# A change to a kernel

A Trainium2 kernel in Tile. Each change is traced through the code before it is run; then its result is given, and at the end why.

## The inputs

From the reference program:

~~~python
D_MODEL = 1024
BATCH = 1
SEQ = 1024
DEPTH = 2
CHUNK = 64
Q_BLOCK = 128
A_HEADS = 8
A_HEAD_DIM = 64
A_WIDTH = A_HEADS * A_HEAD_DIM
IDX_HEADS = 8
IDX_DIM = 64
TOPK_MAX = 256
B_WIDTH = 512
B_GROUPS = 8
SHORT_CONV = 3
C_WIDTH = 512
POOL_WINDOWS = (2, 4, 8, 16)
C_GROUPS = len(POOL_WINDOWS)
C_GROUP_DIM = C_WIDTH // C_GROUPS
D_HEADS = 8
D_NOPE = 64
D_ROPE = 32
D_V = 64
Q_LORA = 384
KV_LORA = 256
ROPE_BASE = 10000.0
D_FF = 2816
FFN_CONV = 3
LN_EPS = 1e-5
RMS_EPS = 1e-6
DN_ALPHA = (2 * DEPTH) ** 0.25
DN_BETA = (8 * DEPTH) ** -0.25
NEG = -1e30
EVEN_SIZES = (A_WIDTH, A_WIDTH, A_WIDTH, IDX_HEADS * IDX_DIM, IDX_DIM, IDX_HEADS,
              B_WIDTH, B_WIDTH, B_WIDTH)
EVEN_IN = sum(EVEN_SIZES)
EVEN_OUT = A_WIDTH + B_WIDTH
ODD_SIZES = (C_WIDTH, Q_LORA, KV_LORA, D_ROPE)
ODD_IN = sum(ODD_SIZES)
ODD_OUT = C_WIDTH + D_HEADS * D_V
N_EVEN = (DEPTH + 1) // 2
N_ODD = DEPTH // 2
kernel_name = "hybrid_streaming_dsa_shortconv_pool_mla"
~~~

The reference program's inputs, by name, type and shape:

~~~text
x: float32 [1, 1024, 1024]
c: float32 [1, 1024]
ada_w: float32 [2, 1024, 6144]
ada_b: float32 [2, 6144]
ln_mix_g: float32 [2, 1024]
ln_mix_b: float32 [2, 1024]
ln_ffn_g: float32 [2, 1024]
ln_ffn_b: float32 [2, 1024]
ev_w_in: float32 [1, 1024, 3656]
ev_conv_w: float32 [1, 3, 512]
ev_w_out: float32 [1, 1024, 1024]
od_w_in: float32 [1, 1024, 1184]
pool_w: float32 [1, 4, 128, 128]
pool_scale: float32 [1, 512]
q_norm_g: float32 [1, 384]
w_uq: float32 [1, 384, 768]
kv_norm_g: float32 [1, 256]
w_ukv: float32 [1, 256, 1024]
od_w_out: float32 [1, 1024, 1024]
ffn_w_up: float32 [2, 1024, 5632]
ffn_conv_w: float32 [2, 3, 5632]
ffn_w_down: float32 [2, 2816, 1024]
~~~

## The kernel

This version passes the check below. Parts that the changes do not touch are left out, as marked.

~~~python
import numpy as np
from contextlib import ExitStack
import concourse.bass as bass
import concourse.tile as tile
from concourse import mybir
from concourse._compat import with_exitstack
F32 = mybir.dt.float32
F32R = mybir.dt.float32r
I32 = mybir.dt.int32
BF16 = mybir.dt.bfloat16
AF = mybir.ActivationFunctionType
ALU = mybir.AluOpType
AX = mybir.AxisListType
PSUM = bass.MemoryType.PSUM
P = 128
D = 1024
S = 1024
KD = D // P
HALF = 512
DEPTH = 2
D_FF = 2816
NPAIR = D_FF // P
GRP = NPAIR // 2
ALPHA = (2 * DEPTH) ** 0.25
LN_EPS = 1e-5
RMS_EPS = 1e-6
TOPK = 256
BIG = 1e30
LOWEST = -3e38
NEGMASK = -float(2 ** 100)
NH = 8
AHEAD = 600
def _tiles(w, cols):
    w = np.asarray(w)
    k = w.shape[0] // P
    return np.ascontiguousarray(
        w[:, cols].reshape(k, P, -1).transpose(1, 0, 2).reshape(P, -1)
    )
def _chan(v):
    v = np.asarray(v)
    return np.ascontiguousarray(v.reshape(-1, P).T)
# ... lines 42 to 171 left out
def trunk(ctx, tc, t, out):
    nc = tc.nc
    V, A, G, T = nc.vector, nc.scalar, nc.gpsimd, nc.tensor
    def pool(name, bufs=1, side="left", space=None):
        if space is not None:
            return tc.tile_pool(name=name, bufs=bufs, space=space, reuse_waits="tile")
        return tc.tile_pool(name=name, bufs=bufs, side=side, reuse_waits="tile")
    cpool = ctx.enter_context(pool("const"))
    wpool = ctx.enter_context(pool("w", bufs=3))
    mm = ctx.enter_context(pool("mm", bufs=4, space=PSUM))
    dram = ctx.enter_context(tc.tile_pool(name="dram", bufs=1, space=bass.MemoryType.DRAM))
    ctx.enter_context(tc.manual_schedule(engines={mybir.EngineType.PE}))
    clock = [0.0]
    later = []
    def spend(us):
        clock[0] += us
    def defer(delay, fn):
        later.append((clock[0] + delay, len(later), fn))
        later.sort(key=lambda e: e[0])
    def tick():
        while later and later[0][0] <= clock[0]:
            later.pop(0)[2]()
    def drain():
        while later:
            later.pop(0)[2]()
    def load(dst, src, eng=None):
        (eng or nc.sync).dma_start(dst, src)
    def const(name, shape, dt=F32, src=None):
        c = cpool.tile(shape, dt, name=name)
        load(c, t[src or name])
        return c
    def bank(name):
        return mm.tile([P, HALF], F32, tag="mm", name=name)
    aux = [None]
    def bank2(name):
        return aux[0].tile([P, S], F32, tag="s", name=name)
    def bank_aux(name):
        return aux[0].tile([P, HALF], F32, tag="aux", name=name)
    def half(hf):
        return slice(hf * HALF, (hf + 1) * HALF)
    def split(hi, lo, src, lo_eng="dve"):
        A.copy(hi, src)
        (V if lo_eng == "dve" else G).tensor_tensor(lo, src, hi.bitcast(F32), ALU.subtract)
    def fetch(src, name):
        raw = wpool.tile([P, 1024], F32, tag="raw", name=f"raw_{name}", bufs=2)
        load(raw[:, : src.shape[-1]], src)
        return raw
    def divide(raw, n, name, lo_eng="dve"):
        hi = wpool.tile([P, 1024], F32R, tag="whi", name=f"whi_{name}")
        lo = wpool.tile([P, 1024], F32R, tag="wlo", name=f"wlo_{name}")
        split(hi[:, :n], lo[:, :n], raw[:, :n], lo_eng=lo_eng)
        return hi[:, :n], lo[:, :n]
    def weights(src, name, lo_eng="dve"):
        raw = fetch(src, name)
        with tc.high_priority(offset=AHEAD):
            return divide(raw, src.shape[-1], name, lo_eng)
    def mm3(ps, w, x, start, stop):
        (wh, wl), (xh, xl) = w, x
        T.matmul(ps, lhsT=wh, rhs=xh, start=start, stop=False)
        T.matmul(ps, lhsT=wh, rhs=xl, start=False, stop=False)
        T.matmul(ps, lhsT=wl, rhs=xh, start=False, stop=stop)
        spend(3 * max(ps.shape[-1], 60) / 2400.0)
    def project(ps, w, m, xs):
        n = len(xs)
        for k in range(n):
            o = slice(k * m, (k + 1) * m)
            mm3(ps, (w[0][:, o], w[1][:, o]), xs[k], k == 0, k == n - 1)
        tick()
    ident = const("ident", [P, P], src="c_id")
    ones_d = cpool.tile([P, P], F32, name="ones_d")
    V.memset(ones_d, 1.0 / D)
    ones = cpool.tile([P, 2], F32, name="ones")
    V.memset(ones, 1.0)
    ones_r = cpool.tile([P, 2], F32R, name="ones_r")
    V.tensor_copy(ones_r, ones)
    cT = const("cT", [P, KD])
    ada_b = const("ada_b", [P, 96])
    ln = const("ln", [P, 8 * DEPTH * 4])
    cond = cpool.tile([P, KD], F32, name="cond")
    A.activation(cond, cT, AF.Silu)
    eps_ln = cpool.tile([P, 1], F32, name="eps_ln")
    V.memset(eps_ln, LN_EPS)
    eps_rms = cpool.tile([P, 1], F32, name="eps_rms")
    V.memset(eps_rms, RMS_EPS)
    mod = [cpool.tile([P, 6, KD], F32, name=f"mod{l}") for l in range(DEPTH)]
    def columns(hi, lo, n):
        ps = bank("cs")
        for j in range(n):
            for x in (hi, lo):
                T.matmul(
                    ps[:, 2 * j : 2 * j + 2],
                    lhsT=x[:, j * P : (j + 1) * P],
                    rhs=ones_r,
                    start=x is hi,
                    stop=x is lo,
                )
        spend(0.06 * n)
        return ps[:, : 2 * n].rearrange("p (a b) -> p a b", b=2)[:, :, 0]
    def set_mod(l, part, c0, c1, ps):
        o = l * 48 + part * 8
        m_ = mod[l][:, part, c0:c1]
        V.tensor_tensor(m_, ps, ada_b[:, o + c0 : o + c1], ALU.add)
        if part % 3:
            V.tensor_scalar(m_, m_, 1.0, None, ALU.add)
    def modulation(tp, l, part, c, delay, bufs=1):
        acc = tp.tile([P, HALF], F32, tag="mod_acc", name="mod_acc", bufs=bufs)
        for k in range(KD):
            raw = tp.tile([P, HALF + 2], F32, tag="u", name="mod_raw", bufs=3 * bufs)[:, :HALF]
            load(raw, t["ada_w"][l, part, c, k])
            if k == 0:
                V.tensor_scalar(acc, raw, cond[:, 0:1], None, ALU.mult)
            else:
                V.scalar_tensor_tensor(acc, raw, cond[:, k : k + 1], acc, ALU.mult, ALU.add)
        hi = tp.tile([P, HALF], F32R, tag="mod_hi", name="mod_hi", bufs=bufs)
        lo = tp.tile([P, HALF], F32R, tag="mod_lo", name="mod_lo", bufs=bufs)
        split(hi, lo, acc)
        defer(delay, lambda: set_mod(l, part, 4 * c, 4 * c + 4, columns(hi, lo, 4)))
    def lnp(which, l):
        o = (which * DEPTH + l) * 8
        return ln[:, o : o + 8]
    def affine(name, l, mix, ml, mp):
        g, b = (lnp(0, l), lnp(1, l)) if mix else (lnp(2, l), lnp(3, l))
        f = cpool.tile([P, 4, KD], F32, name=name)
        V.tensor_scalar(f[:, 0], g, ALPHA, None, ALU.mult)
        V.tensor_scalar(f[:, 1], b, ALPHA, None, ALU.mult)
        V.tensor_tensor(f[:, 2], g, mod[ml][:, mp + 1], ALU.mult)
        V.tensor_tensor(f[:, 3], b, mod[ml][:, mp + 1], ALU.mult)
        V.tensor_tensor(f[:, 3], f[:, 3], mod[ml][:, mp], ALU.add)
        return f
    xa_dram = dram.tile([2, KD, P, HALF], F32, name="xa_dram")
    class Stream:
        def __init__(self, name, norm=True):
            self.s = ExitStack()
            hp = self.s.enter_context(pool(f"h_{name}", side="right"))
            self.t = [hp.tile([P, 2, KD, HALF], F32R, name=f"h_{name}_{i}") for i in range(2)]
            if norm:
                self.r = self.s.enter_context(pool(f"r_{name}", bufs=10, side="right"))
                self.tmp = self.s.enter_context(pool(f"ln_{name}", bufs=2, side="right"))
        def xs(self, hf):
            return [(self.t[hf][:, 0, k], self.t[hf][:, 1, k]) for k in range(KD)]
        def close(self):
            self.s.close()
    class Norm:
        def __init__(self, st, hf, gate, first=False):
            self.st, self.hf, self.gate, self.first = st, hf, gate, first
            self.r = [None] * KD
            self.acc = st.tmp.tile([P, HALF], F32, tag="acc", name="ln_acc")
        def residual(self, dt, ps):
            xa = self.st.tmp.tile([P, HALF], F32, tag="xa", name="xa")
            if self.first:
                load(xa, t["xT"][dt, :, half(self.hf)])
                G.tensor_scalar(xa, xa, ALPHA, 0.0, ALU.mult, ALU.add)
            else:
                load(xa, xa_dram[self.hf, dt])
            self.r[dt] = self.st.r.tile([P, HALF], F32, tag="r", name="r")
            self.gated(dt, ps, xa)
        def more(self, dt, ps):
            self.gated(dt, ps, self.r[dt])
        def gated(self, dt, ps, x):
            with tc.high_priority(offset=AHEAD):
                V.scalar_tensor_tensor(
                    self.r[dt], ps, self.gate[:, dt : dt + 1], x, ALU.mult, ALU.add
                )
        def add(self, dt):
            if dt == 1:
                G.tensor_tensor(self.acc, self.r[0], self.r[1], ALU.add)
            elif dt > 1:
                G.tensor_tensor(self.acc, self.acc, self.r[dt], ALU.add)
        def finish(self, f, h, dst=None, after=None):
            self.f, self.h, self.dst, self.after = f, h, dst, after
            defer(3.0, self.mean)
        def mean(self):
            r, tmp = self.r, self.st.tmp
            mean = bank_aux("ln_mean")
            T.matmul(mean, lhsT=ones_d, rhs=self.acc, start=True, stop=True)
            spend(0.85)
            acc = [tmp.tile([P, HALF], F32, tag=f"sq{e}", name="ln_sq", bufs=1) for e in range(2)]
            for dt in range(KD):
                V.tensor_tensor(r[dt], r[dt], mean, ALU.subtract)
                e = dt % 2
                if dt < 2:
                    A.activation(acc[e], r[dt], AF.Square)
                else:
                    sq = tmp.tile([P, HALF], F32, tag="sq", name="sq")
                    A.activation(sq, r[dt], AF.Square)
                    (G if e else V).tensor_tensor(acc[e], acc[e], sq, ALU.add)
            self.sq = acc
            defer(9.0, self.var)
        def var(self):
            r, tmp, f, hf = self.r, self.st.tmp, self.f, self.hf
            var = bank_aux("ln_var")
            for e in range(2):
                T.matmul(var, lhsT=ones_d, rhs=self.sq[e], start=e == 0, stop=e == 1)
            spend(1.7)
            rstd = tmp.tile([P, HALF], F32, tag="acc", name="rstd")
            A.activation(rstd, var, AF.Sqrt, bias=eps_ln)
            V.reciprocal(rstd, rstd)
            for dt in range(KD):
                V.tensor_tensor(r[dt], r[dt], rstd, ALU.mult)
                xo = tmp.tile([P, HALF], F32, tag="xo", name="xo")
                A.activation(
                    xo, r[dt], AF.Identity, bias=f[:, 1, dt : dt + 1], scale=f[:, 0, dt : dt + 1]
                )
                if self.h is None:
                    load(self.dst[dt, :, half(hf)], xo)
                    continue
                load(xa_dram[hf, dt], xo)
                h32 = tmp.tile([P, HALF], F32, tag="h32", name="h32")
                G.tensor_scalar(
                    h32, r[dt], f[:, 2, dt : dt + 1], f[:, 3, dt : dt + 1], ALU.mult, ALU.add
                )
                split(self.h.t[hf][:, 0, dt], self.h.t[hf][:, 1, dt], h32)
            if self.after is not None:
                self.after()
    class Early:
        def __init__(self, wsrc, k0, gate, first, ysplit, pool):
            self.pool = pool
            self.wsrc, self.k0, self.gate, self.first, self.ysplit = wsrc, k0, gate, first, ysplit
            self.steps = [(0, dt) for dt in range(KD)]
            self.loaded, self.ready = [], []
        def fetch(self):
            if not self.steps:
                return
            hf, dt = self.steps.pop(0)
            raw = self.pool.tile([P, 1024], F32, tag="raw", name=f"raw_{self.wsrc}_e", bufs=2)
            load(raw[:, :HALF], t[self.wsrc][dt][:, self.k0 * P : (self.k0 + 4) * P])
            load(raw[:, HALF:], t["xT"][dt, :, half(hf)] if self.first else xa_dram[hf, dt])
            self.loaded.append((hf, dt, raw))
        def prepare(self):
            if not self.loaded:
                return
            hf, dt, raw = self.loaded.pop(0)
            hi = wpool.tile([P, 1024], F32R, tag="whi", name=f"whi_{self.wsrc}_e")
            lo = wpool.tile([P, 1024], F32R, tag="wlo", name=f"wlo_{self.wsrc}_e")
            split(hi[:, :HALF], lo[:, :HALF], raw[:, :HALF])
            if self.first:
                G.tensor_scalar(raw[:, HALF:], raw[:, HALF:], ALPHA, 0.0, ALU.mult, ALU.add)
            self.ready.append((hf, dt, raw, hi, lo))
        def product(self):
            if self.ready:
                hf, dt, raw, hi, lo = self.ready[0]
                self.ps = bank("early")
                project(self.ps, (hi, lo), P, self.xs)
        def store(self):
            if self.ready:
                hf, dt, raw, hi, lo = self.ready.pop(0)
                xa, ps = raw[:, HALF:], self.ps
                V.scalar_tensor_tensor(xa, ps, self.gate[:, dt : dt + 1], xa, ALU.mult, ALU.add)
                load(xa_dram[hf, dt], xa)
# ... lines 421 to 436 left out
    def out_proj(st, wsrc, k0, ysplit, gate, f, first):
        for hf in range(2):
            ks = range(8) if hf else range(k0, k0 + 4)
            xs = ysplit(hf, ks)
            nm = Norm(st, hf, gate, first and hf)
            for dt in range(KD):
                src = t[wsrc][dt][:, ks[0] * P : (ks[-1] + 1) * P]
                w = weights(src, f"{wsrc}_{hf}_{dt}", lo_eng="pool" if hf else "dve")
                ps = bank("oproj")
                project(ps, w, P, xs)
# ... lines 447 to 449 left out
    def ffn(l, st, gate, f, dst, between=None):
        with ExitStack() as s:
            tmp = s.enter_context(pool(f"ffn_tmp{l}", bufs=2))
            gp = s.enter_context(pool(f"ffn_g{l}"))
            taps = gp.tile([P, 2 * NPAIR, 3], F32, name=f"taps{l}")
            load(taps, t["ffn_conv"][l])
            halo = gp.tile([P, 2 * NPAIR, 2], F32, name=f"halo{l}")
            V.memset(halo, 0.0)
            for hf in range(2):
                xs = st.xs(hf)
                nm = None
                for grp in range(2):
                    g = gp.tile([P, 2, GRP, HALF], F32R, tag="g", name=f"g_{l}_{hf}_{grp}")
                    for j in range(GRP):
                        pr = grp * GRP + j
                        uc = []
                        for c in (pr, NPAIR + pr):
# ... lines 467 to 469 left out
                            u = tmp.tile([P, HALF + 2], F32, tag="u", name="u", bufs=3)
# ... lines 471 to 474 left out
                            y = tmp.tile([P, HALF], F32, tag=f"cv{len(uc)}", name="cv")
# ... lines 476 to 483 left out
                        V.tensor_tensor(val, val, gt, ALU.mult)
                        split(g[:, 0, j], g[:, 1, j], val)
                        if between is not None:
                            between(tmp, hf, grp, j)
# ... lines 488 to 490 left out
                    for dt in range(KD):
# ... lines 492 to 495 left out
                        for k in range(GRP):
                            w, o = (wa, k) if k < 6 else (wb, k - 6)
                            o = slice(o * P, (o + 1) * P)
                            mm3(ps, (w[0][:, o], w[1][:, o]), gx[k], k == 0, k == GRP - 1)
                        if grp == 0:
                            nm.residual(dt, ps)
                        else:
                            nm.more(dt, ps)
                            nm.add(dt)
                        tick()
                nm.finish(f(), None if dst is not None else st, dst)
    class Unit:
        def __init__(self, tmp, psum, i, scores_fn, peak_fn, weigh_fn, v_fn, out_fn):
            self.tmp, self.psum, self.i, self.w = tmp, psum, i, (i + 1) * P
            self.scores_fn, self.peak_fn, self.weigh_fn = scores_fn, peak_fn, weigh_fn
            self.v_fn, self.out_fn = v_fn, out_fn
        def scores(self):
            n = S if self.i >= 4 else HALF
            self.ps = self.psum.tile([P, n], F32, tag=f"s{n}", name="s", bufs=1)
            self.scores_fn(self.ps)
        def peak(self):
            tmp = self.tmp
            if self.i >= 4:
                self.pr = tmp.tile([P, S], F32, tag="prb", name="prb", bufs=2)
            else:
                self.pr = tmp.tile([P, HALF], F32, tag="prs", name="prs", bufs=2)
            self.mx = tmp.tile([P, 1], F32, tag="mx", name="mx", bufs=4)
            self.peak_fn(self.ps[:, : self.w], self.pr[:, : self.w], self.mx)
        def weigh(self):
            self.ss = self.tmp.tile([P, 1], F32, tag="ss", name="ss", bufs=4)
            self.weigh_fn(self.ps[:, : self.w], self.pr[:, : self.w], self.mx, self.ss)
        def invert(self):
            self.rs = self.tmp.tile([P, 1], F32, tag="rs", name="rs", bufs=4)
            V.reciprocal(self.rs, self.ss)
        def normalise(self):
            pr = self.pr[:, : self.w]
            G.tensor_scalar(pr, pr, self.rs, 0.0, ALU.mult, ALU.add)
        def transpose(self):
            self.pt = []
            for c in range(0, self.i + 1, 4):
                m = min(4, self.i + 1 - c)
                pt = bank("pt")
                for j in range(m):
                    T.transpose(
                        pt[:, j * P : (j + 1) * P], self.pr[:, (c + j) * P : (c + j + 1) * P], ident
                    )
                spend(0.11 * m)
                self.pt.append(pt[:, : m * P])
        def evacuate(self):
            for c, pt in enumerate(self.pt):
                n = pt.shape[-1]
                ph = self.tmp.tile([P, HALF], F32R, tag="ph", name="ph", bufs=3)
                pl = self.tmp.tile([P, HALF], F32R, tag="pl", name="pl", bufs=3)
                split(ph[:, :n], pl[:, :n], pt)
                self.pt[c] = (ph, pl)
        def values(self):
            self.yps = self.psum.tile([P, P], F32, tag="y", name="yps", bufs=1)
            vh, vl = self.v_fn()
            for j in range(self.i + 1):
                ph, pl = self.pt[j // 4]
                o = slice((j % 4) * P, (j % 4) * P + P)
                mm3(
                    self.yps[:64], (vh[:, j], vl[:, j]), (ph[:, o], pl[:, o]),
                    j == 0, j == self.i,
                )
        def put(self):
            self.out_fn(self.yps[:64])
    def pipeline(units, tasks):
        n = len(units)
        E = mybir.EngineType
# ... lines 566 to 569 left out
                def run(lag, stage):
                    if 0 <= k - lag < n:
                        getattr(units[k - lag], stage)()
# ... lines 573 to 585 left out
    def scores(ps, i, qhl, khl, rows):
        qc = slice(i * P, (i + 1) * P)
        w = (i + 1) * P
        for c in range(0, w, HALF):
            e = min(c + HALF, w)
            mm3(
                ps[:, c:e],
                (qhl[0][rows, qc], qhl[1][rows, qc]),
                (khl[0][rows, c:e], khl[1][rows, c:e]),
                True,
                True,
            )
    def stack(dst, src, c, scale=None):
        for n in range(2):
            own, rest = slice(64 * n, 64 * n + 64), slice(64 - 64 * n, 128 - 64 * n)
            A.copy(dst[n][own, c], src[own])
            V.tensor_tensor(dst[n][rest, c], src[own], dst[n][own, c].bitcast(F32), ALU.subtract)
    def scores2(ps, i, q, kh, kl, rows):
        qc = slice(i * P, (i + 1) * P)
        w = (i + 1) * P
        for c in range(0, w, HALF):
            e = min(c + HALF, w)
            T.matmul(ps[:, c:e], lhsT=q[:, qc], rhs=kh[:, c:e], start=True, stop=False)
            T.matmul(ps[:, c:e], lhsT=q[rows, qc], rhs=kl[rows, c:e], start=False, stop=True)
            spend(2 * max(e - c, 256) / 2400.0)
    auxs = ExitStack()
    aux[0] = auxs.enter_context(pool("sp", bufs=2, space=PSUM))
    ev = ExitStack()
    evp = ev.enter_context(pool("ev", side="right"))
    dd = [None, None] + [evp.tile([P, (i + 1) * P], F32, name=f"dd{i}") for i in range(2, 8)]
    dtab = evp.tile([P, S], F32, name="dtab")
    qs = evp.tile([P, 4], F32, name="qs")
    evs = ExitStack()
    evsp = evs.enter_context(pool("evs", side="right"))
    lim = evsp.tile([P, 12], F32, name="lim")
    bits = evsp.tile([P, 31, 6], I32, name="bits")
    ctap = evsp.tile([P, 4, 3], F32, name="ctap")
    h = Stream("m0", norm=False)
    ipx = ExitStack()
    ip = ipx.enter_context(pool("idx", side="right"))
    tmp = ipx.enter_context(pool("idxtmp", bufs=2, side="right"))
    start = ExitStack()
    tmp0 = start.enter_context(pool("start", bufs=3))
    kih = ip.tile([P, S], F32R, name="kih")
    kil = ip.tile([P, S], F32R, name="kil")
    wiT = ip.tile([P, S], F32, name="wiT")
    wi = ip.tile([P, 8, 8], F32, name="wi")
    qi = ip.tile([P, 8, S], F32R, name="qi")
    def start_load(k):
        raw = tmp0.tile([P, KD, 2 * P], F32, tag="ada0", name="ada0")
        load(raw, t["ada_0"][k])
        x = tmp.tile([P, S], F32, tag="rl", name="x")
        load(x, t["xT"][k], A)
        acc = tmp0.tile([P, 2 * P], F32, tag="acc0", name="acc0", bufs=2)
        V.tensor_scalar(acc, raw[:, 0], cond[:, 0:1], None, ALU.mult)
        for j in range(1, KD):
            V.scalar_tensor_tensor(acc, raw[:, j], cond[:, j : j + 1], acc, ALU.mult, ALU.add)
        hi = tmp0.tile([P, 2 * P], F32R, tag="hi0", name="hi0", bufs=2)
        lo = tmp0.tile([P, 2 * P], F32R, tag="lo0", name="lo0", bufs=2)
        split(hi, lo, acc)
        return x, hi, lo
    def start_mod(k, x, hi, lo):
        ps = columns(hi, lo, 2)
        for part in range(2):
            set_mod(0, part, k, k + 1, ps[:, part : part + 1])
        A.activation(x, x, AF.Identity, bias=mod[0][:, 0, k : k + 1], scale=mod[0][:, 1, k : k + 1])
        for hf in range(2):
            split(h.t[hf][:, 0, k], h.t[hf][:, 1, k], x[:, half(hf)])
    w_first = [None] * 3
    first = [
        (0, 72, bank2("kiwi")),
        (1, P, bank2("qi0")),
        (2, P, [bank("qi1a"), bank("qi1b")]),
    ]
    def start_products(k):
        for n, m, ps in first:
            for hf in range(2):
                d = ps[hf] if isinstance(ps, list) else ps[:m, half(hf)]
                o = slice(k * m, (k + 1) * m)
                w = w_first[n]
                mm3(
                    d, (w[0][:, o], w[1][:, o]), (h.t[hf][:, 0, k], h.t[hf][:, 1, k]),
                    k == 0, k == KD - 1,
                )
    pend = []
    for k in range(KD):
        pend.append(start_load(k))
        if k == 1:
            w_first[0] = weights(t["w_kiwi"], "kiwi", lo_eng="pool")
            w_first[1] = weights(t["w_ev"][0], "qi0", lo_eng="pool")
        if k == 3:
            w_first[2] = weights(t["w_ev"][1], "qi1", lo_eng="pool")
        if k >= 1:
            start_mod(k - 1, *pend[k - 1])
        if k >= 4:
            start_products(k - 4)
    start_mod(KD - 1, *pend[KD - 1])
    for k in range(4, 8):
        start_products(k)
    load(dtab, t["c_dist"])
    load(qs, t["c_qs"])
    load(lim, t["c_lim"])
    load(bits, t["c_bits"].rearrange("p (a b) -> p a b", b=6))
    load(ctap, t["ev_conv"])
    for hf in range(2):
        c = half(hf)
        ps = first[0][2][:, c]
        for o in (0, 64):
            A.copy(kih[o : o + 64, c], ps[0:64])
            V.tensor_tensor(
                kil[o : o + 64, c], ps[0:64], kih[o : o + 64, c].bitcast(F32), ALU.subtract
            )
        A.mul(wiT[64:72, c], ps[64:72], 8 ** -0.5 * 64 ** -0.5)
        stack((qi[:, 0], qi[:, 1]), first[1][2][:, c], c)
        stack((qi[:, 2], qi[:, 3]), first[2][2][hf], c)
    start.close()
    modx = ExitStack()
    modp = modx.enter_context(pool("modp"))
    for m in (2, 3):
        w = weights(t["w_ev"][m], f"qi{m}", lo_eng="pool")
        for hf in range(2):
            c = half(hf)
            ps = bank("qi")
            project(ps, w, P, h.xs(hf))
            stack((qi[:, 2 * m], qi[:, 2 * m + 1]), ps, c)
            modulation(modp, 0, m, hf, 10.0, bufs=2)
    ps = bank("wit")
    for i in range(8):
        T.transpose(ps[:, 8 * i : 8 * i + 8], wiT[64:72, i * P : (i + 1) * P], ident[64:72, 64:72])
    V.tensor_copy(wi, ps[:, 0:64].rearrange("p (a b) -> p a b", b=8))
    for i in range(7, 1, -1):
        w_ = (i + 1) * P
        if i > 3:
            modulation(modp, 0, 4 + i % 2, (7 - i) // 2, 10.0, bufs=2)
        for hd in range(8):
            rows = slice(64 * (hd % 2), 64 * (hd % 2) + 64)
            ps = bank2("idx_s")
            scores2(ps, i, qi[:, hd], kih, kil, rows)
            tick()
            rl = tmp.tile([P, S], F32, tag="rl", name="rl")
            A.activation(rl[:, :w_], ps[:, :w_], AF.Relu)
            wc = wi[:, i, hd : hd + 1]
            if hd == 0:
                V.tensor_scalar(dd[i], rl[:, :w_], wc, None, ALU.mult)
            else:
                V.scalar_tensor_tensor(dd[i], rl[:, :w_], wc, dd[i], ALU.mult, ALU.add)
    drain()
    modx.close()
    ipx.close()
    prj = ExitStack()
    tmp = prj.enter_context(pool("prj", bufs=1, side="right"))
    sel = ExitStack()
    tk = sel.enter_context(pool("tk", side="right"))
    eq = tk.tile([P, S], F32, name="eq")
    pre = tk.tile([P, S], F32, name="pre")
    junk = [x.bitcast(BF16)[:, o : o + S] for x in (eq, pre) for o in (0, S)]
    turn = [0]
    def count(cnt, d, w, thr, op):
        turn[0] += 1
        V.tensor_scalar(junk[turn[0] % 4][:, :w], d, thr, 0.0, op, ALU.add, accum_out=cnt)
    class Rows:
        def __init__(self, b0):
            def small(n, dt=F32):
                return tk.tile([P, 3], dt, name=f"{n}{b0}")
            self.cnt = [tk.tile([P, 1], F32, name=f"cnt{b0}_{j}") for j in range(3)]
            self.pos, self.sig, self.kk = small("pos"), small("sig"), small("kk")
            self.tau, self.cand, self.ok = small("tau", I32), small("cand", I32), small("ok", I32)
            self.all, self.xt, self.need = small("all"), small("xt"), small("need")
            self.b0 = b0
            self.blk = [(j, dd[b0 + j + 2], (b0 + j + 3) * P) for j in range(3)]
        def exclude(self, j):
            _, d, w = self.blk[j]
            V.memset(d[0:64, w - 64 : w], LOWEST)
        def gather(self):
            for j in range(3):
                V.tensor_copy(self.all[:, j : j + 1], self.cnt[j])
        def setup(self):
            b0 = self.b0
            for j, d, w in self.blk:
                self.exclude(j)
                count(self.cnt[j], d, w, 0.0, ALU.is_ge)
            self.gather()
            V.tensor_scalar(self.pos, self.all, float(TOPK), None, ALU.is_ge)
            V.tensor_scalar(self.sig, self.pos, 2.0, -1.0, ALU.mult, ALU.add)
            V.tensor_tensor(self.kk, self.pos, lim[:, 6 + b0 : 9 + b0], ALU.mult)
            V.tensor_tensor(self.kk, self.kk, lim[:, b0 : b0 + 3], ALU.add)
            for j, d, w in self.blk:
                V.tensor_scalar(d, d, self.sig[:, j : j + 1], None, ALU.mult)
                self.exclude(j)
            V.memset(self.tau, 0)
        def propose(self, bit):
            b = bits[:, bit, self.b0 : self.b0 + 3]
            return [lambda: V.tensor_tensor(self.cand, self.tau, b, ALU.bitwise_or)]
        def counts(self):
            c = self.cand.bitcast(F32)
            return [
                lambda j=j, d=d, w=w: count(self.cnt[j], d, w, c[:, j : j + 1], ALU.is_ge)
                for j, d, w in self.blk
            ]
        def decide(self):
            return [
                lambda j=j: V.tensor_tensor(
                    self.ok[:, j : j + 1], self.cnt[j], self.kk[:, j : j + 1], ALU.is_ge
                )
                for j in range(3)
            ] + [lambda: V.copy_predicated(self.tau, self.ok, self.cand)]
        def result(self):
            V.tensor_tensor(self.xt, self.tau.bitcast(F32), self.sig, ALU.mult)
            for j, d, w in self.blk:
                V.tensor_scalar(d, d, self.sig[:, j : j + 1], None, ALU.mult)
                self.exclude(j)
                count(self.cnt[j], d, w, self.xt[:, j : j + 1], ALU.is_gt)
            self.gather()
            V.tensor_scalar(self.need, self.all, -1.0, float(TOPK), ALU.mult, ALU.add)
        def mask(self):
            for j, d, w in self.blk:
                x1 = self.xt[:, j : j + 1]
                V.tensor_scalar(eq[:, :w], d, x1, None, ALU.is_equal)
                V.tensor_tensor_scan(pre[:, :w], eq[:, :w], eq[:, :w], 0.0, ALU.add, ALU.bypass)
                V.scalar_tensor_tensor(
                    eq[:, :w], pre[:, :w], self.need[:, j : j + 1], eq[:, :w], ALU.is_le, ALU.mult
                )
                V.scalar_tensor_tensor(d, d, x1, eq[:, :w], ALU.is_gt, ALU.add)
                V.tensor_scalar(d, d, BIG, -BIG, ALU.mult, ALU.add)
                V.tensor_tensor(d, d, dtab[:, S - w :], ALU.add)
    with tc.manual_schedule(engines={mybir.EngineType.DVE}):
        rows_ = [Rows(0), Rows(3)]
        for r in rows_:
            r.setup()
        other = []
        for step in range(31):
            for r in rows_:
                todo = r.counts()
                if step == 0:
# ... lines 820 to 826 left out
                while other:
                    other.pop(0)()
                other = r.decide() + (r.propose(29 - step) if step < 30 else [])
        for fn in other:
            fn()
# ... lines 832 to 838 left out
    q32 = evq.tile([P, 4, S], F32, name="q32")
    yb = evq.tile([P, 4, S], F32, name="yb")
    evkv = ExitStack()
    evk = evkv.enter_context(pool("evk"))
    k32 = evk.tile([P, 4, S], F32, name="k32")
    v32 = evk.tile([P, 8, 4 * P], F32, name="v32")
    with prj:
        for m in range(8):
            w = weights(t["w_ev"][20 + m], f"qk{m}", lo_eng="pool")
            for hf in range(2):
                ps = bank("qk")
                project(ps, w, P, h.xs(hf))
                if m < 4:
                    A.activation(q32[:, m, half(hf)], ps, AF.Copy, scale=qs[:, m : m + 1])
                else:
                    A.copy(k32[:, m - 4, half(hf)], ps)
        def to_rows(vt, m, hf):
            ps = bank("vT")
            for j in range(4):
                T.transpose(ps[:, j * P : (j + 1) * P], vt[:, j * P : (j + 1) * P], ident)
            spend(0.45)
            A.copy(
                v32[:, hf * 4 : hf * 4 + 4, m * P : (m + 1) * P],
                ps.rearrange("p (a b) -> p a b", b=P),
            )
        for m in range(4):
            w = weights(t["w_ev"][4 + m], f"v{m}", lo_eng="pool")
            for hf in range(2):
                ps = bank("v")
                project(ps, w, P, h.xs(hf))
                vt = tmp.tile([P, HALF], F32, tag="vt", name="vt")
                A.copy(vt, ps)
                defer(2.0, lambda vt=vt, m=m, hf=hf: to_rows(vt, m, hf))
        for m in range(4):
            wc = weights(t["w_ev"][12 + m], f"cg{m}", lo_eng="pool")
            wx = weights(t["w_ev"][16 + m], f"xb{m}", lo_eng="pool")
            wb = weights(t["w_ev"][8 + m], f"bg{m}", lo_eng="pool")
            prev = None
            for hf in range(2):
                ps = bank("cg")
                project(ps, wc, P, h.xs(hf))
                cg = tmp.tile([P, HALF], F32, tag="cg", name="cg")
# ... lines 881 to 883 left out
                xb = tmp.tile([P, HALF], F32, tag="xb", name="xb")
                A.copy(xb, ps)
                u = tmp.tile([P, HALF + 2], F32, tag="cx", name="cx", bufs=2)
                if hf == 0:
                    G.memset(u[:, 0:2], 0.0)
                else:
                    A.copy(u[:, 0:2], prev[:, HALF:])
                G.tensor_tensor(u[:, 2:], cg, xb, ALU.mult)
# ... lines 892 to 906 left out
    with ExitStack() as s:
# ... lines 908 to 911 left out
        def prepare(m):
            shapes = (("q", [P, S]), ("k", [P, S]), ("v", [P, 8, P]))
            for nm, shape in shapes:
                pairs[m, nm] = tuple(
                    pp.tile(shape, F32R, tag=nm + e, name=nm + e) for e in "hl"
                )
            for hf in range(2):
                c, r = half(hf), slice(4 * hf, 4 * hf + 4)
                for nm, o in (("q", c), ("k", c), ("v", r)):
                    src = {"q": q32[:, m, c], "k": k32[:, m, c]}.get(nm)
                    if src is None:
                        src = v32[:, r, m * P : (m + 1) * P]
                    hi, lo = pairs[m, nm]
                    split(hi[:, o], lo[:, o], src)
                    if m:
                        yield
        def unit(m, i, n):
# ... lines 929 to 931 left out
            def peak(ps, pr, mx):
                V.tensor_tensor_reduce(
                    out=pr, in0=ps, in1=dd[i] if i >= 2 else dtab[:, S - w :],
                    scale=-slope, scalar=-LOWEST, op0=ALU.add, op1=ALU.min, accum_out=mx,
                )
            def weigh(ps, pr, mx, ss):
                A.activation(pr, pr, AF.Exp, bias=mx, scale=-1.0, accum_out=ss)
# ... lines 939 to 951 left out
        ysp = s.enter_context(pool("ybs")).tile([P, 2, 4, HALF], F32R, name="ybs")
        def ysplit(hf, xs):
            for k in range(4):
                split(ysp[:, 0, k], ysp[:, 1, k], yb[:, k, half(hf)], lo_eng="pool")
                xs.append((ysp[:, 0, k], ysp[:, 1, k]))
                yield
# ... lines 958 to 968 left out
    with ExitStack() as s:
        yp = s.enter_context(pool("ysp"))
        def ysplit(hf, ks):
            xs = []
            for k in ks:
                y = yp.tile([P, 2, HALF], F32R, tag="y", name=f"y_{hf}", bufs=8)
                split(y[:, 0], y[:, 1], (ya if k < 4 else yb)[:, k % 4, half(hf)])
                xs.append((y[:, 0], y[:, 1]))
            return xs
        out_proj(h, "w_evo", 0, ysplit, mod[0][:, 2], fm[0], True)
    evy.close()
    def between(tp, hf, grp, j):
        if j % 3 == 1 and (grp or j > 6):
            n = hf * 6 + grp * 2 + j // 3 - (0 if grp else 2)
            modulation(tp, 1, n // 2, n % 2, 22.0)
    def after_mix():
        if ff[0] is None:
            ff[0] = affine("ff0", 0, False, 1, 0)
        return ff[0]
# ... lines 988 to 990 left out
    rope = odp.tile([P, S], F32, name="rope")
    load(rope, t["c_rope"])
    icnt = odp.tile([P, 4, 16], F32, name="icnt")
    load(icnt, t["c_cnt"].rearrange("p (a b) -> p a b", b=16))
    pws = odp.tile([P, 4], F32, name="pws")
    load(pws, t["pool_s"])
    latg = odp.tile([P, 5], F32, name="latg")
    load(latg, t["lat_g"])
    mask = odp.tile([1, 192], F32R, name="mask")
    ones_lat = odp.tile([P, 2, P], F32, name="ones_lat")
    V.memset(ones_lat[:, 0], 1.0 / 384)
    V.memset(ones_lat[:, 1], 1.0 / 256)
    lat = odp.tile([P, 2, 5, S], F32R, name="lat")
    yc = dram.tile([2, 4, P, HALF], F32, name="yc_dram")
    yd = dram.tile([2, 4, P, HALF], F32, name="yd_dram")
    kr = dram.tile([2, 32, S], F32R, name="kr_dram")
    def rotate(dst, ps, a0, rtab0, c, tmp, tag1, tag2):
        t1 = tmp.tile([P, HALF], F32, tag=tag1, name="rot1", bufs=2)
        t2 = tmp.tile([P, HALF], F32, tag=tag2, name="rot2", bufs=1)
        V.tensor_tensor(t1[64:96], ps[a0 : a0 + 32], rope[rtab0 : rtab0 + 32, c], ALU.mult)
        V.tensor_tensor(
            t2[64:96], ps[a0 + 32 : a0 + 64], rope[rtab0 + 32 : rtab0 + 64, c], ALU.mult
        )
        V.tensor_tensor(dst, t1[64:96], t2[64:96], ALU.add)
    with ExitStack() as s:
        tmp = s.enter_context(pool("odprj", bufs=1))
        mraw = tmp.tile([1, 192], F32, tag="pu", name="mraw")
        load(mraw, t["c_mask"])
        V.tensor_copy(mask, mraw)
        edge = tmp.tile([P, 4, 16], F32, name="edge")
        V.memset(edge, 0.0)
        def latents(hf, z, acc, n, mi, lo):
            ps = bank("ms")
            T.matmul(ps, lhsT=ones_lat[:, mi], rhs=acc, start=True, stop=True)
            spend(0.85)
            rstd = tmp.tile([P, HALF], F32, tag="zrstd", name="zrstd")
            A.activation(rstd, ps, AF.Sqrt, bias=eps_rms)
            V.reciprocal(rstd, rstd)
            for m in range(n):
                V.scalar_tensor_tensor(
                    z[m], z[m], latg[:, lo + m : lo + m + 1], rstd, ALU.mult, ALU.mult
                )
                split(lat[:, 0, lo + m, half(hf)], lat[:, 1, lo + m, half(hf)], z[m])
        def mix(hf, m, ph, pl):
            w = weights(t["pool_w"][m], f"pool{hf}_{m}")
            ps = bank("pool")
            project(ps, w, P, [(ph, pl)])
            yt = tmp.tile([P, HALF], F32, tag="zsq", name="yt")
            A.mul(yt, ps, pws[:, m : m + 1])
            load(yc[hf, m], yt)
        for hf in range(2):
            c = half(hf)
            xs = h.xs(hf)
            for base, n, mi, lo in ((4, 3, 0, 0), (7, 2, 1, 3)):
                z = []
                acc = tmp.tile([P, HALF], F32, tag="zacc", name="zacc", bufs=2)
                for m in range(n):
                    w = weights(t["w_od"][base + m], f"lat{hf}_{base + m}", lo_eng="pool")
                    ps = bank("lat")
                    project(ps, w, P, xs)
                    z.append(h.r.tile([P, HALF], F32, tag="r", name="z"))
                    with tc.high_priority(offset=AHEAD):
                        A.copy(z[m], ps)
                        if m == 0:
                            A.activation(acc, ps, AF.Square)
                        else:
                            sq = tmp.tile([P, HALF], F32, tag="zsq", name="zsq")
                            A.activation(sq, ps, AF.Square)
                            V.tensor_tensor(acc, acc, sq, ALU.add)
                defer(
                    9.0 if mi == 0 else 6.0, lambda hf=hf, z=z, acc=acc, n=n, mi=mi, lo=lo: latents(hf, z, acc, n, mi, lo)
                )
            w = weights(t["w_kr"], f"kr{hf}", lo_eng="pool")
            ps = bank("kr")
            project(ps[:64], w, 64, xs)
            kr32 = tmp.tile([P, HALF], F32, tag="zacc", name="kr32", bufs=2)
            rotate(kr32[64:96], ps, 0, 0, c, tmp, "zacc", "zsq")
            krh = tmp.tile([P, HALF], F32R, tag="pdh", name="krh")
            krl = tmp.tile([P, HALF], F32R, tag="pdl", name="krl")
            split(krh[64:96], krl[64:96], kr32[64:96])
            load(kr[0, :, c], krh[64:96], G)
            load(kr[1, :, c], krl[64:96], G)
            for m in range(4):
                w = weights(t["w_od"][m], f"u{hf}_{m}", lo_eng="pool")
                ps = bank("u")
                project(ps, w, P, xs)
                u = tmp.tile([P, 16 + HALF], F32, tag="pu", name="pu")
# ... lines 1078 to 1082 left out
                for e in range(m + 1):
                    sh = 1 << e
                    a = 16 - (2 << m) + (2 << e)
                    n_ = tmp.tile([P, 16 + HALF], F32, tag=f"pw{e % 2}", name="pw")
                    V.tensor_tensor(n_[:, a:], s_[:, a:], s_[:, a - sh : 16 + HALF - sh], ALU.add)
                    s_ = n_
                pd = tmp.tile([P, HALF], F32, tag="zacc", name="pd", bufs=2)
                win = 2 << m
                if hf == 0:
                    V.tensor_tensor(s_[:, 16:32], s_[:, 16:32], icnt[:, m], ALU.mult)
                    V.tensor_tensor(pd[:, 0:16], s_[:, 16:32], u[:, 16:32], ALU.subtract)
                    o = 16
                else:
                    o = 0
                V.scalar_tensor_tensor(
                    pd[:, o:], s_[:, 16 + o :], 1.0 / win, u[:, 16 + o :], ALU.mult, ALU.subtract
                )
                ph = h.r.tile([P, HALF], F32R, tag="r", name="pdh")
                pl = h.r.tile([P, HALF], F32R, tag="r", name="pdl")
                split(ph, pl, pd)
                defer(9.0, lambda hf=hf, m=m, ph=ph, pl=pl: mix(hf, m, ph, pl))
        drain()
    h.close()
    auxs.close()
    with ExitStack() as s:
# ... lines 1108 to 1112 left out
        v32 = vp.tile([P, 8, HALF], F32, name="mv32")
        kk_, qq_, vv_ = {}, {}, {}
        def prepare_k(m):
            kh = [pp.tile([P, S], F32R, tag="kh", name="kh", bufs=3) for _ in range(2)]
            kl = [pp.tile([P, S], F32R, tag="kl", name="kl", bufs=3) for _ in range(2)]
            for e in range(2):
                kk_[2 * m + e] = (kh[e], kl[e])
            raw = fetch(t["w_uk"][m], f"uk{m}")
            yield
            yield
            w = divide(raw, t["w_uk"].shape[-1], f"uk{m}")
            yield
            for e in range(2):
                load(kh[e][64:96], kr[0], G)
                load(kl[e][64:96], kr[1], G)
            for hf in range(2):
# ... lines 1129 to 1132 left out
                for e in range(2):
                    split(kh[e][0:64, c], kl[e][0:64, c], ps[64 * e : 64 * e + 64])
        def prepare_q(hd):
            raw = fetch(t["w_uq"][hd], f"uq{hd}")
            qh = pp.tile([P, S], F32R, tag="qh", name="qh")
            ql = pp.tile([P, S], F32R, tag="ql", name="ql")
            qq_[hd] = (qh, ql)
            yield
            yield
            w = divide(raw, t["w_uq"].shape[-1], f"uq{hd}")
            yield
            qts = []
            for hf in range(2):
# ... lines 1146 to 1149 left out
                qt = tmp.tile([P, HALF], F32, tag="q32", name="qt")
# ... lines 1151 to 1154 left out
            for c, qt in qts:
                split(qh[0:96, c], ql[0:96, c], qt[0:96], lo_eng="pool")
        def prepare_v(hd):
            vh = pp.tile([P, 8, 64], F32R, tag="vh", name="vh")
            vl = pp.tile([P, 8, 64], F32R, tag="vl", name="vl")
            vv_[hd] = (vh, vl)
            split(vh, vl, v32[:, :, 64 * hd : 64 * hd + 64], lo_eng="pool")
            yield
        def at_once(g):
            for _ in g:
                pass
        def unit(hd, i):
            w_ = (i + 1) * P
            m, n = hd // 2, hd % 2
            def sc(ps):
                scores(ps, i, qq_[hd], kk_[hd], slice(0, 96))
                T.matmul(
                    ps[:, w_ - 64 : w_], lhsT=mask[:, 0:128], rhs=mask[:, 128:192],
                    start=False, stop=True, skip_group_check=True,
                )
            def peak(ps, pr, mx):
                V.tensor_reduce(mx, ps, AX.X, ALU.max, negate=True)
            def weigh(ps, pr, mx, ss):
                A.activation(pr, ps, AF.Exp, bias=mx, accum_out=ss)
            def put(ps):
                y = tmp.tile([64, P], F32, tag="yo", name="yo")
                A.copy(y, ps)
                c = (i % 4) * P
                load(yd[i // 4, m, 64 * n : 64 * n + 64, c : c + P], y)
# ... lines 1184 to 1198 left out
        for hd in range(NH):
            if hd:
                if hd % 2 == 0:
                    tasks.append((8 * hd - 8, prepare_k(hd // 2)))
                tasks.append((8 * hd - 9 if hd > 1 else 0, prepare_q(hd)))
                tasks.append((8 * hd - 3, prepare_v(hd)))
            units += [unit(hd, j) for i in range(4) for j in (i, i + 4)]
        ycp = s.enter_context(pool("ycs"))
        ysp = ycp.tile([P, 2, 4, HALF], F32R, name="ycs")
        def ysplit(hf, xs):
            for k in range(4):
                src = ycp.tile([P, HALF], F32, tag="ycl", name="ycl")
                load(src, yc[hf, k])
                yield
                yield
                split(ysp[:, 0, k], ysp[:, 1, k], src, lo_eng="pool")
                xs.append((ysp[:, 0, k], ysp[:, 1, k]))
        early = Early("w_odo", 0, mod[1][:, 2], False, ysplit, ycp)
# ... lines 1217 to 1222 left out
    with ExitStack() as s:
        yp = s.enter_context(pool("ysp2"))
        def ysplit2(hf, ks):
            xs = []
            for k in ks:
                src = yp.tile([P, HALF], F32, tag="ydl", name="ydl", bufs=6)
                load(src, yc[hf, k] if k < 4 else yd[hf, k - 4])
                y = yp.tile([P, 2, HALF], F32R, tag="y", name=f"yo_{hf}", bufs=12)
                split(y[:, 0], y[:, 1], src)
                xs.append((y[:, 0], y[:, 1]))
            return xs
        out_proj(h, "w_odo", 4, ysplit2, mod[1][:, 2], fm[1], False)
    last = cpool.tile([P, 2, KD], F32, name="last")
# ... lines 1236 to 1241 left out
def build(nc, arrays):
    t = {
        k: nc.dram_tensor(f"in_{k}", v.shape, mybir.dt.from_np(v.dtype), kind="ExternalInput").ap()
        for k, v in arrays.items()
    }
    out = nc.dram_tensor("out_xT", (KD, P, S), F32, kind="ExternalOutput").ap()
    with tile.TileContext(nc) as tc:
        trunk(tc, t, out)
def kernel(**inputs):
    import concourse.bacc as bacc
    from concourse.bass_utils import run_bass_kernel_spmd
    arrays = layout(inputs)
    nc = bacc.Bacc("TRN2", target_bir_lowering=False, num_devices=1)
    build(nc, arrays)
    r = run_bass_kernel_spmd(nc, [{f"in_{k}": v for k, v in arrays.items()}], core_ids=[0])
    y = r.results[0]["out_xT"].reshape(D, S)
    return np.ascontiguousarray(y.T)[None]
~~~

## The check

Each version is built for the chip and then run in the instruction-level simulator with its race detector on. The run must end, and the outputs must be finite and agree with the reference within bounds. A version can fail by a data race, a semaphore race, a deadlock, NaN or inf, wrong values, a read of memory that it has not written, or a refusal by the build. The simulator fills memory that was never written with NaN and refuses most reads of bytes that still belong to an earlier tile. Tile gives a tile its slot at its first write; tiles of one tag take their slots in the order in which the code first writes them, while other ready work may be reordered; a deadlock over slots is found when the kernel is built.

## Change 1, to the kernel above

~~~diff
--- before.py
+++ after.py
@@ -273,18 +273,25 @@
         V.tensor_tensor(m_, ps, ada_b[:, o + c0 : o + c1], ALU.add)
         if part % 3:
             V.tensor_scalar(m_, m_, 1.0, None, ALU.add)
-    def modulation(tp, l, part, c, delay, bufs=1):
-        acc = tp.tile([P, HALF], F32, tag="mod_acc", name="mod_acc", bufs=bufs)
+    def modulation(tp, l, part, c, delay, bufs=1, eng="dve"):
+        acc = tp.tile([P, HALF], F32, tag=f"mod_acc_{eng}", name="mod_acc", bufs=1 if eng == "pool" else bufs)
         for k in range(KD):
-            raw = tp.tile([P, HALF + 2], F32, tag="u", name="mod_raw", bufs=3 * bufs)[:, :HALF]
+            tag = "u" if eng == "dve" else "u_pool"
+            raw = tp.tile([P, HALF + 2], F32, tag=tag, name="mod_raw", bufs=4 if bufs == 2 else 3)[:, :HALF]
             load(raw, t["ada_w"][l, part, c, k])
-            if k == 0:
-                V.tensor_scalar(acc, raw, cond[:, 0:1], None, ALU.mult)
+            ck = cond[:, k : k + 1]
+            if eng == "pool":
+                x = raw if k else acc
+                G.tensor_scalar(x, raw, ck, 0.0, ALU.mult, ALU.add)
+                if k:
+                    G.tensor_tensor(acc, acc, x, ALU.add)
+            elif k == 0:
+                V.tensor_scalar(acc, raw, ck, None, ALU.mult)
             else:
-                V.scalar_tensor_tensor(acc, raw, cond[:, k : k + 1], acc, ALU.mult, ALU.add)
+                V.scalar_tensor_tensor(acc, raw, ck, acc, ALU.mult, ALU.add)
         hi = tp.tile([P, HALF], F32R, tag="mod_hi", name="mod_hi", bufs=bufs)
         lo = tp.tile([P, HALF], F32R, tag="mod_lo", name="mod_lo", bufs=bufs)
-        split(hi, lo, acc)
+        split(hi, lo, acc, lo_eng=eng)
         defer(delay, lambda: set_mod(l, part, 4 * c, 4 * c + 4, columns(hi, lo, 4)))
     def lnp(which, l):
         o = (which * DEPTH + l) * 8
@@ -708,7 +715,7 @@
             ps = bank("qi")
             project(ps, w, P, h.xs(hf))
             stack((qi[:, 2 * m], qi[:, 2 * m + 1]), ps, c)
-            modulation(modp, 0, m, hf, 10.0, bufs=2)
+            modulation(modp, 0, m, hf, (10.0, 20.0)[hf], bufs=2, eng=("dve", "pool")[hf])
     ps = bank("wit")
     for i in range(8):
         T.transpose(ps[:, 8 * i : 8 * i + 8], wiT[64:72, i * P : (i + 1) * P], ident[64:72, 64:72])
@@ -716,7 +723,10 @@
     for i in range(7, 1, -1):
         w_ = (i + 1) * P
         if i > 3:
-            modulation(modp, 0, 4 + i % 2, (7 - i) // 2, 10.0, bufs=2)
+            e = i % 2
+            modulation(
+                modp, 0, 4 + (7 - i) // 2, e, (10.0, 20.0)[e], bufs=2, eng=("dve", "pool")[e]
+            )
         for hd in range(8):
             rows = slice(64 * (hd % 2), 64 * (hd % 2) + 64)
             ps = bank2("idx_s")
~~~

### Trace

**Step 1. The diff, hunk by hunk.**
- `modulation` gains `eng`. The accumulator tag becomes `mod_acc_dve` (`bufs` slots) or `mod_acc_pool` (one slot). Raw tiles use tag `u` or `u_pool`, with 4 slots for `bufs=2`, else 3.
- The pool branch does `G.tensor_scalar` into `acc` for k=0, and in place in `raw` then `G.tensor_tensor(acc, acc, x, ALU.add)` for k>0.
- `split(hi, lo, acc, lo_eng=eng)` moves the subtraction to GpSimd for pool calls. Tags `mod_hi` and `mod_lo` stay shared by both kinds, with `bufs` slots each.
- In the `m in (2, 3)` loop the delay is 10 for hf=0 and 20 (pool) for hf=1.
- In the index loop part is `4 + (7 - i) // 2`, c is `e = i % 2`, and delay and engine are picked by `e`.

**Step 2. Are all modulation columns still produced?** The first loop gives parts 2 and 3, c 0 and 1. The second gives i=7: part 4, c=1; i=6: part 4, c=0; i=5: part 5, c=1; i=4: part 5, c=0. All eight (part, c) pairs appear once, and `set_mod` writes `4 * c` to `4 * c + 4`. Coverage is complete.

**Step 3. Is the pool arithmetic legal and right?** At k=0, `x` is `acc`, so `acc = raw * ck + 0`. At k=1, `raw` becomes `raw * c1` and `acc` gains it; k=7 does the same. Operands are `raw`, `acc` and `cond`, all SBUF, so the Trainium skill's rule that GpSimd cannot access PSUM is kept. Each core reads only its own partitions of `acc`, and Tile adds the semaphores. The result is the same sum with a separate rounding per product. `cond` is written by the Silu activation beforehand. The low half also reads only SBUF: `acc` and `hi.bitcast(F32)`.

**Step 4. Does `modp` fit?** With 32-byte padding, `mod_acc_dve` is 4096, `mod_acc_pool` 2048, `u` and `u_pool` 8 × 2080 = 16640, and `mod_hi` and `mod_lo` 8192, in all 30976 bytes.
- The `start` pool, closed just before, held ada0 3 × 8192, plus acc0, hi0 and lo0 at 2 × 1024 each: 30720. The peak rises by 256 bytes over that phase.
- Right side: ev 21024, evs 896, h 65536, idx 45312, idxtmp 8192: 140960. Left: w 32768 and constants about 2816.
- Total about 207520 against about 212,800 usable. About 5.3 KiB remains, so space is no obstacle on the printed allocations.

**Step 5. Does the ffn call still agree on tags?** `between` calls with `bufs=1` and default `eng`, so tag `u` has 3 slots, equal to the `bufs=3` of ffn's own `u`. The tag `mod_acc_dve` is unique there. This is consistent.

**Step 6. In what order do the deferred `columns` reach TensorE?** PE is under `tc.manual_schedule`, so its order is the code order. `defer` sorts by due time. Take the clock as 0 at the start of the `m` loop, with `later` empty. `project` spends 8 × 3 × 512 / 2400 = 5.12, and `columns` with n=4 spends 0.24.
- Call A (part 2, c0, dve): clock 5.12, due 15.12.
- Call B (part 2, c1, pool): clock 10.24, due 30.24.
- Third `project` ends at 15.36; its `tick` runs columns(A), clock 15.60. Call C (part 3, c0, dve): due 25.60.
- Call D (part 3, c1, pool): clock 20.72, due 40.72.
- i=7, call E (part 4, c1, pool): the clock is still 20.72, since the `wit` transposes spend nothing; due 40.72. Each head then spends 2 × 1024 / 2400 = 0.853. After six heads the clock is 25.84, and columns(C) runs. The end of i=7 is about 27.79.
- i=6, call F (part 4, c0, dve): due 37.79. Heads spend 0.747. After four the clock is 30.78, and columns(B) runs. The end is about 34.0.
- i=5, call G (part 5, c1, pool): due about 54.0. Heads spend 0.64. After six heads the clock is about 37.84, and columns(F) runs.
- columns(D) and columns(E), due 40.72, come only later, during i=4.

PE order is therefore A, C, B, F, D, E, and so on.

**Step 7. Can two slots of `mod_hi` serve this order?** The first writes, in code order, are A, B, C, D, E, F.
- A and B take the two slots. C takes the slot of A after columns(A). columns(C) needs nothing later.
- D waits with B and C in the slots. columns(C) comes first on PE and frees one, so D is written. columns(B) frees the other, so E is written.
- F is written after D and E, which now hold both slots. `hi` of D is last read by columns(D), and `hi` of E by columns(E). F's `A.copy(hi, src)` must wait for one of these.
- columns(F) reads F's `hi` and stands on PE before both columns(D) and columns(E). PE cannot pass columns(F), because its order is fixed.

The cycle is: columns(F) waits for F's `hi`, which waits for a slot, which waits for columns(D) or columns(E), which stand behind columns(F). `mod_lo`, also with two slots, closes the same cycle.

**Step 8. Could the cycle be avoided by other timing or slot order?** F's delay ends before D's if the clock moves by less than 10 between the calls. It moves by 8 × 0.853 + 0.24 = 7.07, all from printed `spend` calls. An initial clock offset shifts every due time alike. Even in one shared tick, the sort would put 37.79 before 40.72. Letting F take a slot ahead of D or E is barred, since tiles of one tag are first written in code order. Before the change all delays here were 10, so columns ran in first-write order and no such inversion existed. The final `drain()` comes too late to alter the order.

**Step 9. Remaining places.** `mod_acc_pool` has one slot: E's accumulation waits for D's `split`, which waits for columns(C) or columns(B), both earlier on PE. That alone is sound. `u_pool` tiles are freed after each accumulation. The new name `e` in the loop is read only in the `modulation` call there.

**Step 10. Weighing.** Arithmetic, coverage, engine legality and, on the printed sizes, space all close. The unequal delays over the shared two-slot tags `mod_hi` and `mod_lo` give a circular wait in the i=6 and i=5 trips that does not depend on run-time timing. The forecast is that the build finds a slot deadlock before any value is computed.

Verdict before the run: it deadlocks (chance of passing: 4 in 100).

### Result

The version deadlocked.

~~~text
DeadlockException: Deadlock detected!
Tile whi_qk3_2232 (needed by I-2234, InstTensorCopy from kernel.py::213) is waiting for a slot of tag 'whi' of pool 'w' (bufs=3); all of that tag's slots are held by whi_qk0_2058, whi_qk1_2116, whi_qk2_2174.
Tile raw_qk5_2346 (needed by I-2347, InstDMACopy from kernel.py::198) is waiting for a slot of tag 'raw' of pool 'w' (bufs=2); all of that tag's slots are held by raw_qk3_2230, raw_qk4_2288.
Tile mod_hi_985 (needed by I-987, InstTensorCopy from kernel.py::213) is waiting for a slot of tag 'mod_hi' (without tag= or offset=, a tile's tag is its name) of pool 'modp' (bufs=2); all of that tag's slots are held by mod_hi_836, mod_hi_882.
If the tiles on a line above must be live at the same time, raise bufs= for their tag or give some of them another tag.
  line 1265, in kernel: build(nc, arrays)
  line 1258, in build: with tile.TileContext(nc) as tc:
~~~

## Trying a fix

Step 7 found it: mod_hi_985 is call F's tile, barred by mod_hi_836 and mod_hi_882 (D and E) in pool modp (bufs=2). The whi and raw lines are queued behind it. Each delay class needs its own mod_hi and mod_lo tags; one slot each keeps the space.

~~~diff
--- before.py
+++ after.py
@@ -290,6 +290,6 @@
             else:
                 V.scalar_tensor_tensor(acc, raw, ck, acc, ALU.mult, ALU.add)
-        hi = tp.tile([P, HALF], F32R, tag="mod_hi", name="mod_hi", bufs=bufs)
-        lo = tp.tile([P, HALF], F32R, tag="mod_lo", name="mod_lo", bufs=bufs)
+        hi = tp.tile([P, HALF], F32R, tag=f"mod_hi_{eng}", name="mod_hi", bufs=1)
+        lo = tp.tile([P, HALF], F32R, tag=f"mod_lo_{eng}", name="mod_lo", bufs=1)
         split(hi, lo, acc, lo_eng=eng)
         defer(delay, lambda: set_mod(l, part, 4 * c, 4 * c + 4, columns(hi, lo, 4)))
~~~

Within one engine's tags every delay is equal, so columns run in first-write order: A, C, F for dve and B, D, E for pool. A waiting split then depends only on columns already earlier on PE. Four one-slot tags of 2048 bytes still total 8192, so modp stays at 30976. The remaining risk is a second fault hidden by the deadlock, such as the pool branch's arithmetic in the build; one slot can delay a split but closes no cycle. Chance of passing: 90 in 100.

The patched version passed the check.

The pass confirms that separate `mod_hi` and `mod_lo` tags remove the circular wait, and that the deadlock hid no second fault that the check finds; the patched version was not run on a chip. The patch cures the fault for the check. It gives up the second `hi`/`lo` slot, so each split into `modp` after an engine's first waits for the previous `columns` of that engine's calls. "Each delay class needs its own" tags is too strong: a third shared slot would also let call F in. The message does not name the calls; D, E and F are inferred.

## Why change 1 failed

Tiles of one tag are first written in code order, and `tc.manual_schedule` fixes the order of TensorE. So a tile's `columns` may overtake those of earlier tiles only while a slot is left for it. The first half is the stated slot order, the second the code. Before the change every delay into `modp` was 10.0, so due order was first-write order. It is so again within each engine's tags.

On a chip. The build stops while the instructions are being ordered, so no program exists and nothing reaches a chip.

The trace in hindsight. Steps 6 and 7 decided it, by replaying the clock and then the two slots. Recounted: 5.12 per `project`, 0.853, 0.747 and 0.64 per head, due times 37.79 against 40.72, and order A, C, B, F, D, E all hold. The space figures 30976, 30720 and 140960 also hold. Step 4 rested on the printed allocations only. The result settles that the cycle is found at build time and names `mod_hi` directly; `mod_lo`, which step 7 put in the same cycle, is not named. No space refusal was reported first, and the patched version holds the same 8192 bytes of `mod_hi` and `mod_lo` tiles in `modp` (four tags of one slot each in place of two tags of two); it was built and ran, so the failing total fits as well.

To carry over. When deferred consumers sorted by due time get unequal delays on a fixed-order engine, replay the clock and compare consumer order with first-write order for each shared tag. An overtaking consumer is fatal once the tiles it overtakes hold every slot its own tile needs.
